# A change to a kernel

A Trainium2 kernel in Tile for eight cores. Each change is traced through the code before it is run; then its result is given, and at the end why.

## The inputs

From the reference program:

~~~python
D_MODEL = 1024
BATCH = 1
SEQ = 2048
DEPTH = 1
M_HEADS = 4
M_DH = D_MODEL // 8
M_W = M_HEADS * M_DH
M_CHUNK = 64
CONV_K = 4
F_HEADS = 8
F_DH = D_MODEL // 16
F_W = F_HEADS * F_DH
Q_BLOCK = 128
D_MIX = M_W + F_W
EPS = 1e-6
SPLITS = (M_W, M_W, M_W, M_W, M_W, M_HEADS, M_HEADS,
          F_W, F_W, F_W, F_W, F_HEADS)
SPLIT_IDX = [int(s) for s in np.cumsum(SPLITS)[:-1]]
D_IN = int(sum(SPLITS))
kernel_name = "hymba_mlstm_fox_adaln_layer"
_drawn_inputs = setup_float32
def setup_float32(seed: int = 0) -> dict:
    key = jax.random.key(0)
    ks = jax.random.split(key, 16)
    f32 = jnp.float32
    x = jax.random.normal(ks[0], (BATCH, SEQ, D_MODEL), f32)
    c = jax.random.normal(ks[1], (BATCH, D_MODEL), f32)
    norm_g = 1.0 + 0.02 * jax.random.normal(ks[2], (DEPTH, D_MODEL), f32)
    w_ada = 0.5 * D_MODEL ** -0.5 * jax.random.normal(ks[3], (DEPTH, D_MODEL, 3 * D_MODEL), f32)
    b_ada = 0.02 * jax.random.normal(ks[4], (DEPTH, 3 * D_MODEL), f32)
    w_in = D_MODEL ** -0.5 * jax.random.normal(ks[5], (DEPTH, D_MODEL, D_IN), f32)
    conv_w = CONV_K ** -0.5 * jax.random.normal(ks[6], (DEPTH, CONV_K, 2 * M_W), f32)
    conv_b = 0.01 * jax.random.normal(ks[7], (DEPTH, 2 * M_W), f32)
    b_igate = 0.1 * jax.random.normal(ks[8], (DEPTH, M_HEADS), f32)
    b_fgate_m = (jnp.linspace(3.0, 6.0, M_HEADS, dtype=f32)[None, :]
                 + 0.1 * jax.random.normal(ks[9], (DEPTH, M_HEADS), f32))
    mlstm_norm_g = 1.0 + 0.02 * jax.random.normal(ks[10], (DEPTH, M_W), f32)
    b_fgate_f = (jnp.linspace(1.0, 5.0, F_HEADS, dtype=f32)[None, :]
                 + 0.1 * jax.random.normal(ks[11], (DEPTH, F_HEADS), f32))
    fox_qnorm_g = 1.0 + 0.02 * jax.random.normal(ks[12], (DEPTH, F_DH), f32)
    fox_knorm_g = 1.0 + 0.02 * jax.random.normal(ks[13], (DEPTH, F_DH), f32)
    w_out = D_MIX ** -0.5 * jax.random.normal(ks[14], (DEPTH, D_MIX, D_MODEL), f32)
    return {"x": x, "c": c, "norm_g": norm_g, "w_ada": w_ada, "b_ada": b_ada,
            "w_in": w_in, "conv_w": conv_w, "conv_b": conv_b, "b_igate": b_igate,
            "b_fgate_m": b_fgate_m, "mlstm_norm_g": mlstm_norm_g, "b_fgate_f": b_fgate_f,
            "fox_qnorm_g": fox_qnorm_g, "fox_knorm_g": fox_knorm_g, "w_out": w_out}
def setup_float32(seed=0):
    import zlib
    import numpy as np
    out = dict(_drawn_inputs(seed))
    spreads = {}
    factors = {'norm_g': 6.396,
     'b_ada': 2.937,
     'conv_b': 64.0,
     'b_igate': 64.0,
     'mlstm_norm_g': 29.023,
     'fox_qnorm_g': 8.0,
     'fox_knorm_g': 8.0}
    for name, (base, spread) in spreads.items():
        noise = np.random.default_rng([zlib.crc32(name.encode()), seed]).standard_normal(out[name].shape)
        drawn = base * np.exp(spread * noise) if base else spread * noise
        out[name] = __import__('jax').numpy.asarray(drawn.astype(out[name].dtype))
    for name, factor in factors.items():
        out[name] = (out[name] * factor).astype(out[name].dtype)
    return out
def setup_inputs():
    return {k: jnp.asarray(v).astype(jnp.bfloat16) for k, v in setup_float32(0).items()}
~~~

## The kernel

This version passes the check below. Parts that the changes do not touch are left out, as marked.

~~~python
import math
import concourse.bass as bass
from concourse import mybir
ACT = mybir.ActivationFunctionType
ALU = mybir.AluOpType
AX = mybir.AxisListType
BF = mybir.dt.bfloat16
F32 = mybir.dt.float32
P = 128
PAD = 4
GROUPS = [list(range(8))]
NEG = -1.0e30
EPS = 1e-6
LNS = math.log(1.0 / math.sqrt(128.0))
# ... lines 15 to 17 left out
def kernel(tc, ins, outs):
# ... lines 19 to 21 left out
    par = pid % 2
    hd = pid // 2
    V, S, G, T = nc.vector, nc.scalar, nc.gpsimd, nc.tensor
    from contextlib import ExitStack
    with ExitStack() as es:
        sb = es.enter_context(tc.sbuf_pool(name="sb", bufs=1))
        big = es.enter_context(tc.sbuf_pool(name="big", bufs=1))
        w1 = es.enter_context(tc.sbuf_pool(name="w1", bufs=1))
        xhp = es.enter_context(tc.sbuf_pool(name="xhp", bufs=2))
        q2p = es.enter_context(tc.sbuf_pool(name="q2p", bufs=16))
        wk = es.enter_context(tc.sbuf_pool(name="wk", bufs=2))
        ps = es.enter_context(tc.psum_pool(name="ps", bufs=2))
        ps1 = es.enter_context(tc.psum_pool(name="ps1", bufs=1))
        def mm_tile(name="mm"):
            return ps.tile([P, 512], F32, tag="mm", name=name)
        def s_tile(dt=F32, name="S"):
            return ps.tile([P, 2048 if dt == BF else 1024], dt, tag="S", name=name)
        def tp_tile(dt, name="tp"):
            return ps1.tile([P, 1024 if dt == BF else 512], dt, tag="tp", name=name)
        dinfo = mybir.DependencyInfo(mybir.DependencyClass.Sync, mybir.DependencyReason.DATA)
        rows = sb.tile([32, P], BF, name="rows")
        crows = sb.tile([16, P], BF, name="crows")
        wa = w1.tile([P, 8, 384], BF, tag="wa", name="wa")
# ... lines 45 to 51 stand in the diff
        gq = sb.tile([P, 64], BF, name="gq")
        gk = sb.tile([P, 64], BF, name="gk")
        gm_ = sb.tile([P, P], BF, name="gm_")
        gbb = sb.tile([P, 3], BF, name="gbb")
        gb = sb.tile([P, 3], F32, name="gb")
        xs = sb.tile([P, 4, 512], BF, name="xs")
        win = ins["w_in"][0].rearrange("(k p) c -> p k c", p=P)
        for h in range(2):
            nc.sync.dma_start(out=xo[:, h, :], in_=ins["x"][0, bass.ds(pid * 128 + 1024 * h, 128), :])
# ... lines 61 to 64 left out
        for s in range(4):
            nc.sync.dma_start(out=wf[:, :, 64 * s:64 * s + 64], in_=win[:, :, bass.ds(pid * 64 + 2568 + 512 * s, 64)])
        nc.sync.dma_start(out=wf[:, :, 256:257], in_=win[:, :, bass.ds(pid + 4616, 1)])
        nc.sync.dma_start(out=wf[:, :, 257:265], in_=win[:, :, 2560:2568])
        nc.sync.dma_start(out=gq[:], in_=ins["fox_qnorm_g"][0:1, :].broadcast_to([P, 64]))
        nc.sync.dma_start(out=gk[:], in_=ins["fox_knorm_g"][0:1, :].broadcast_to([P, 64]))
        for q in range(2):
            nc.sync.dma_start(out=crows[4 * q:4 * q + 4, :], in_=ins["conv_w"][0, :, bass.ds(hd * 128 + 512 * q, 128)])
            nc.sync.dma_start(out=crows[8 + q:9 + q, :], in_=ins["conv_b"][0:1, bass.ds(hd * 128 + 512 * q, 128)])
        nc.sync.dma_start(out=gbb[:, 0:1], in_=ins["b_fgate_f"][0:1, bass.ds(pid, 1)].broadcast_to([P, 1]))
        nc.sync.dma_start(out=gbb[:, 1:2], in_=ins["b_igate"][0:1, bass.ds(hd, 1)].broadcast_to([P, 1]))
        nc.sync.dma_start(out=gbb[:, 2:3], in_=ins["b_fgate_m"][0:1, bass.ds(hd, 1)].broadcast_to([P, 1]))
# ... lines 77 to 81 left out
        def mid_loads(dep):
            ld = after(dep)
            for s in range(2):
                ld(wqk[:, :, 128 * s:128 * s + 128], win[:, :, bass.ds(hd * 128 + 512 * s, 128)])
        def late_loads(dep):
            ld = after(dep)
            for s, o in enumerate((1024, 1536, 2048)):
                ld(wm[:, :, 128 * s:128 * s + 128], win[:, :, bass.ds(hd * 128 + o, 128)])
# ... lines 90 to 95 left out
        idf = sb.tile([P, P], F32, name="idf")
# ... lines 97 to 105 left out
        flag = sb.tile([P, 1], F32, name="flag")
        V.memset(ones[:], 1.0)
        V.memset(idf[:], 0.0)
        G.affine_select(out=idf[:], in_=idf[:], compare_op=ALU.not_equal, fill=1.0, base=0,
                        pattern=[[-1, P]], channel_multiplier=1)
# ... lines 111 to 130 left out
        def late(d, dep):
            tc.add_manual_dep(d.ins, dep.ins.name, dinfo, reason="not before it is needed")
# ... lines 133 to 141 left out
        def prep_c(h):
            tp = s_tile(BF, "tpx")
# ... lines 144 to 167 left out
        def bias_rows(c0, w, n, dst, na=2):
# ... lines 169 to 172 left out
        with tc.manual_schedule(engines={mybir.EngineType.PE, mybir.EngineType.Activation, mybir.EngineType.DVE}):
            V.tensor_copy(idb[:], idf[:])
            tp = tp_tile(BF)
# ... lines 176 to 190 left out
            tp = tp_tile(BF)
# ... lines 192 to 210 left out
            bfc = S.copy(Bf[:], bp[:, 0:265])
        more_constants()
        gqk = sb.tile([P, 64], F32, name="gqk")
        qa = sb.tile([P, 16, P], BF, name="qa")
        ka = w1.tile([P, 16, P], BF, tag="B", name="ka")
        late(G.memset(qa[:], 0.0), pows[1])
        late(G.memset(ka[:], 0.0), pows[1])
        G.memset(qa[:, :, 64:67], 1.0)
        G.memset(ka[:, :, 67:68], 1.0)
# ... lines 220 to 222 left out
        late(V.scalar_tensor_tensor(gqk[:], gq[:], 0.125, gk[:], ALU.mult, ALU.mult), bfc)
        def group_a(gi):
            u = us[gi]
            g4 = slice(gi * 4, gi * 4 + 4)
            if gi < 3:
                G.tensor_copy(ug[:, g4, 0:9], u[:, :, 256:265])
            sq = w1.tile([P, 4, P], F32, tag="Dm", name="sq")
            S.activation(sq[:], u[:, :, 0:128], ACT.Square)
            kg = wk.tile([P, 4, 64], F32, tag="kg", name="kg")
            G.tensor_tensor(kg[:], u[:, :, 64:128], gqk[:].unsqueeze(1).broadcast_to([P, 4, 64]), ALU.mult)
            rs = wk.tile([P, 8], F32, tag="rs", name="rs")
            V.tensor_reduce(rs[:], sq[:].rearrange("p r (a d) -> p (r a) d", a=2), AX.X, ALU.add)
            V.tensor_scalar(rs[:], rs[:], 1.0 / 64, EPS, ALU.mult, ALU.add)
            G.tensor_tensor(rs[:], rs[:], mhalf[:, 0:8], ALU.pow)
            G.tensor_copy(va[:, g4, 0:64], u[:, :, 128:192])
            tz = wk.tile([P, 4, 64], F32, tag="tz", name="tz")
            S.activation(tz[:], u[:, :, 192:256], ACT.Tanh, scale=0.5)
            V.scalar_tensor_tensor(sz[:, g4, :], tz[:], 1.0, u[:, :, 192:256], ALU.add, ALU.mult)
            return kg, rs
        def group_b(gi, kr):
            u = us[gi]
            g4 = slice(gi * 4, gi * 4 + 4)
            kg, rs = kr
            rsv = rs[:].rearrange("p (r a) -> p r a", a=2)
            V.tensor_tensor(qa[:, g4, 0:64], u[:, :, 0:64], rsv[:, :, 0:1].broadcast_to([P, 4, 64]), ALU.mult)
# ... lines 248 to 261 stand in the diff
        V.memset(ex[:], 0.0)
        cum = sb.tile([P, 2, 16], F32, name="cum")
        nf = sb.tile([P, 16], F32, name="nf")
        nf2 = sb.tile([P, 16], F32, name="nf2")
        def fox_pair(rt):
            pa = s_tile()
            for a in range(2):
                for k in range(8):
                    T.matmul(pa[:, a * 512:a * 512 + 265], hraw[:, (rt + a) // 8, (rt + a) % 8, k * P:(k + 1) * P],
                             wfs[:, k, 0:265], start=(k == 0), stop=(k == 7))
            if rt // 4 not in us:
                us[rt // 4] = wk.tile([P, 4, 266], F32, tag="u", name="u")
            V.tensor_tensor(us[rt // 4][:, rt % 4:rt % 4 + 2, 0:265],
                            pa[:].rearrange("p (a b) -> p a b", a=2)[:, :, 0:265],
                            Bf[:].unsqueeze(1).broadcast_to([P, 2, 265]), ALU.add)
        qkT = [None, None]
        wh = sb.tile([P, 10], F32, name="wh")
        dg = sb.tile([P, 8, P], BF, name="dg")
        bq = sb.tile([P, 2], F32, name="bq")
        bqf = sb.tile([P, 2], F32, name="bqf")
        Bm = sb.tile([P, 384], F32, name="Bm")
        bhl = sb.tile([2, 256], BF, name="bhl")
        bl2 = sb.tile([2, 2, 256], BF, name="bl2")
        ones2 = sb.tile([2, P], BF, name="ones2")
        def qk_fold():
            bp = ps1.tile([P, 512], F32, tag="O", name="bq_ps")
            for q in range(2):
                for k in range(8):
                    T.matmul(bp[:, 2 * q:2 * q + 2], wqk[:, k, q * P:(q + 1) * P], shb[:, k, :],
                             start=(k == 0), stop=(k == 7))
            V.tensor_reduce(bq[:], bp[:, 0:4].rearrange("p (a b) -> p a b", a=2), AX.X, ALU.add)
            V.tensor_scalar(bqf[:], bq[:], flag[:], None, ALU.mult)
        to = sb.tile([P, 8, P], F32, name="to")
        vm = sb.tile([P, 8, 132], BF, name="vm")
        gz = w1.tile([P, 8, P], F32, tag="wa", name="gz")
        gmh = sb.tile([P, P], F32, name="gmh")
        kn_ = sb.tile([P, 8, P], BF, name="kn_")
        V.memset(vm[:, :, 128:129], 1.0)
        V.memset(ones2[:], 1.0)
        uTs = [None, None]
        def own(r, k):
            return hown[:, r, k * P:(k + 1) * P]
        def qk_proj(q):
# ... lines 305 to 325 stand in the diff
            qkT[q] = qk_
            pend_ = []
            for h in range(2):
                pc = mm_tile()
                for t in range(4):
                    b0 = PAD - 3 + t + h * 512
                    T.matmul(pc[:], dg[:, 4 * q + t, :], uT[:, b0:b0 + 512], start=(t == 0), stop=(t == 3))
                    yield 0.26
                th = xhp.tile([P, 512], F32, tag="xh", name="th")
                S.activation(th[:], pc[:], ACT.Tanh, scale=0.5, bias=wh[:, 8 + q:9 + q])
                sv = wk.tile([P, 512], F32, tag="junk", name="sv")
                S.activation(sv[:], pc[:], ACT.Identity, scale=0.5, bias=wh[:, 8 + q:9 + q])
                pend_.append((h, th, sv))
            for h, th, sv in pend_:
                V.scalar_tensor_tensor(qk_[:, h * 512:(h + 1) * 512], th[:], 1.0, sv[:], ALU.add, ALU.mult)
        def v_proj():
            pa = s_tile()
            for r in range(8):
# ... lines 344 to 370 stand in the diff
        mv = sb.tile([P, 8, 2], F32, name="mv")
        hs = w1.tile([P, 8, P], F32, tag="wf", name="hs")
# ... lines 373 to 388 stand in the diff
                G.tensor_tensor(vwe[:, h4, 0:129], vm[:, h4, 0:129], we[:, h4].unsqueeze(2).broadcast_to([P, 4, 129]),
                                ALU.mult)
        ceb = sb.tile([P, 130], BF, name="ceb")
        V.memset(ceb[:, 129:130], 0.0)
        def end_mm():
            ce = ps1.tile([P, 512], F32, tag="O", name="ce")
            for j in range(8):
                T.matmul(ce[:, 0:129], kn_[:, j, :], vwe[:, j, 0:129], start=(j == 0), stop=(j == 7))
            V.tensor_copy(ceb[:, 0:129], ce[:, 0:129])
            cea = sb.tile([P, 8, 130], BF, name="cea")
            with tc.collective(replica_groups=GROUPS, shared_outs=[cea[:]], sems=1, stream="m") as cc:
                n0 = cc.remote_dma_broadcast_einops(cea[:], ceb[:], remote_sem=cc.sems[0], repeat="R p f -> S p R f")
                cc.wait_inc(cc.sems[0], n0, acquire=[cea[:]])
            return cea
        def vws_part():
            G.tensor_tensor(vws[:, :, 0:129], vm[:, 0:7, 0:129], wsj[:, 0:7].unsqueeze(2).broadcast_to([P, 7, 129]),
                            ALU.mult)
        def mlstm_prep(h4):
            mb = mm_tile()
# ... lines 408 to 431 stand in the diff
            for jj in range(4):
                cs = slice((j4 * 4 + jj) * P, (j4 * 4 + jj + 1) * P)
                T.matmul(sp[:, jj * P:(jj + 1) * P], kmT[:, cs], qT[:, cs], start=True, stop=True)
                yield 0.07
            s4 = slice(j4 * 4, j4 * 4 + 4)
            V.tensor_tensor(sts[:, s4, :], Wt[:, s4, :], sp[:].rearrange("p (a b) -> p a b", a=4), ALU.mult)
        def mlstm_c0(cea):
            V.tensor_scalar(C[:], cea[:, bass.ds(hd * 2, 1), 0:129].rearrange("p a b -> p (a b)"), flag[:], None, ALU.mult)
# ... lines 440 to 456 stand in the diff
            V.bn_stats(bs[:], hs[:, j, :])
            V.bn_aggr(mv[:, j, :], bs[:])
            V.scalar_tensor_tensor(hs[:, j, :], hs[:, j, :], mv[:, j, 0:1], gz[:, j, :], ALU.subtract, ALU.mult)
        def m4(z):
            c4 = slice(z * 4, z * 4 + 4)
            V.scalar_tensor_tensor(dn[:, c4], nms[:, c4, 128], -1.0, em[:, c4], ALU.mult, ALU.max)
            V.tensor_tensor(dn[:, c4], dn[:, c4], nms[:, c4, 128], ALU.max)
            rc = sb.tile([P, 4], F32, name=f"rc{z}")
            V.reciprocal(rc[:], dn[:, c4])
            V.tensor_scalar(rc[:], rc[:], 0.5, None, ALU.mult)
            vv = sb.tile([P, 4], F32, name=f"vv{z}")
            V.tensor_tensor(vv[:], mv[:, c4, 1], rc[:], ALU.mult)
            V.tensor_tensor(vv[:], vv[:], rc[:], ALU.mult)
            V.tensor_scalar(vv[:], vv[:], EPS, None, ALU.add)
            G.tensor_tensor(vv[:], vv[:], mhalf[:, 0:4], ALU.pow)
            return rc, vv
        def m5(z, rv):
            rc, vv = rv
            V.tensor_tensor(vv[:], vv[:], rc[:], ALU.mult)
            for jj in range(4):
                jz = z * 4 + jj
                G.tensor_tensor(ym[z][:, 2 * jj:2 * jj + 2, :],
                                hs[:, jz, :].unsqueeze(1).broadcast_to([P, 2, P]),
                                vv[:, jj:jj + 1].unsqueeze(2).broadcast_to([P, 2, P]), ALU.mult)
# ... lines 481 to 488 left out
        def do_max(i):
            n = (i + 1) * P
            npair = 1 if n <= 1024 else 2
            res = qa[:, i, 67:68]
            if i == 0:
                sp_ = s_tile()
                T.matmul(sp_[:, 0:P], q1[:, 0:P], kT[:, 0:P], start=True, stop=False)
                T.matmul(sp_[:, 0:P], idb[:], maskS[:], start=False, stop=True)
                V.tensor_reduce(res, sp_[:, 0:P], AX.X, ALU.max, negate=True)
                yield 0.3
                return
            w = n // (2 * npair)
            mx = wk.tile([P, 2], F32, tag="mx", name="mx")
            for pr in range(npair):
                sp_ = s_tile()
                for h in range(2):
                    c0 = (2 * pr + h) * w
                    last = c0 + w == n
                    T.matmul(sp_[:, h * 512:h * 512 + w], q1[:, i * P:(i + 1) * P], kT[:, c0:c0 + w],
                             start=True, stop=not last)
                    if last:
                        T.matmul(sp_[:, h * 512 + w - P:h * 512 + w], idb[:], maskS[:], start=False, stop=True)
                V.tensor_reduce(res if npair == 1 else mx[:, pr:pr + 1],
                                sp_[:].rearrange("p (a b) -> p a b", a=2)[:, :, 0:w], AX.XY, ALU.max,
                                negate=(npair == 1))
                yield w / 480.0
            if npair == 2:
                V.tensor_reduce(res, mx[:], AX.X, ALU.max, negate=True)
        def do_q2(i):
            tq = tp_tile(BF)
            T.transpose(tq[:, 0:P], qa[:, i, :], idb[:])
            q2 = q2p.tile([P, P], BF, tag="q2", name="q2")
            S.copy(q2[:], tq[:, 0:P])
            q2s[i] = q2
# ... lines 523 to 526 left out
        def do_att(i):
# ... lines 528 to 532 left out
            for g in range(ngr):
                lo, hi = edges[g], edges[g + 1]
                st_ = s_tile()
                for jj in range(hi - lo):
                    j = lo + jj
                    T.matmul(st_[:, jj * P:(jj + 1) * P], kT[:, j * P:(j + 1) * P], q2[:],
                             start=True, stop=(j != i))
                    if j == i:
                        T.matmul(st_[:, jj * P:(jj + 1) * P], idb[:], maskT[:], start=False, stop=True)
                pt = wk.tile([P, 1024], BF, tag="pt", name="pt")
                S.activation(pt[:, 0:(hi - lo) * P], st_[:, 0:(hi - lo) * P], ACT.Exp)
                flush()
                def pv(lo=lo, hi=hi, pt=pt):
                    if lo == 0:
                        o_box.append(ps1.tile([P, 512], F32, tag="O", name="O"))
# ... lines 548 to 551 left out
                    if hi == nb:
                        rd = wk.tile([P, 1], F32, tag="rd", name="rd")
                        V.reciprocal(rd[:], o_[:, 64:65])
                        t = i % 4
                        V.scalar_tensor_tensor(yf[i // 4][:, 2 * t:2 * t + 2, :],
                                               o_[:, 0:64].unsqueeze(1).broadcast_to([P, 2, 64]), rd[:],
                                               sz[:, i, :].unsqueeze(1).broadcast_to([P, 2, 64]), ALU.mult, ALU.mult)
                pend.append(pv)
                yield 0.3 + 0.1 * (hi - lo)
# ... lines 561 to 563 left out
                                                    rearrange="R p S f -> S p R f")
                cc.wait_inc(cc.sems[0], n0, acquire=[yfr[q][:]])
        yT2 = w1.tile([P, 2, 8, P], BF, tag="xT", name="yT2")
        yTs = [yT2[:, 0], yT2[:, 1]]
        def finish_a(q):
            tp_ = tp_tile(BF)
# ... lines 570 to 576 stand in the diff
            for h in range(4):
                T.transpose(tp_[:, h * P:(h + 1) * P], yfr[q][:, 2 * h:2 * h + 2, :].rearrange("p a b -> p (a b)"),
                            idb[:])
# ... lines 580 to 586 stand in the diff
            V.tensor_tensor(ob[:], xs[:, q, :], po[:], ALU.add)
            if q == 0:
                obrs.append(big.tile([P, 4, 8, 512], BF, tag="big", name="obr"))
            obr = obrs[0][:, q]
            with tc.collective(replica_groups=GROUPS, shared_outs=[obr], sems=1, stream="o") as cc:
                n0 = cc.remote_dma_broadcast_einops(obr, ob[:], remote_sem=cc.sems[0], repeat="R p f -> S p R f")
# ... lines 593 to 596 left out
        queue = []
        def fill(t):
            while t > 0 and queue:
                try:
                    t -= next(queue[0])
                except StopIteration:
                    queue.pop(0)
        def drain():
            fill(1e9)
        with tc.manual_schedule(engines=engs):
            krs = {}
            for rt in range(0, 16, 2):
                fox_pair(rt)
                if rt % 4 == 2 and rt < 14:
                    krs[rt // 4] = group_a(rt // 4)
                if rt in (4, 8, 12):
                    group_b(rt // 4 - 1, krs[rt // 4 - 1])
                if rt == 4:
                    tp = tp_tile(BF)
                    T.transpose(tp[:, 0:10], crows[0:10, :], idb[0:10, 0:10])
                    S.copy(wh[:, 0:8], tp[:, 0:8])
# ... lines 618 to 623 stand in the diff
                        S.activation(wqk[:, k, :], wqk[:, k, :], ACT.Copy, scale=av[:, k:k + 1])
            bpm = ps1.tile([P, 512], F32, tag="O", name="bpm")
            bias_rows(0, wm, 384, bpm, 1)
            V.tensor_copy(ug[:, 12:16, 0:9], us[3][:, :, 256:265])
            for c, o in enumerate((slice(0, 1), bass.ds(hd + 1, 1), bass.ds(hd + 5, 1))):
                V.tensor_scalar(gt[:, c, :], ug[:, :, o].rearrange("p r o -> p (r o)"), gb[:, c:c + 1], None, ALU.add)
            gf = gt[:, 0:3:2, :]
            ab = sb.tile([P, 2, 16], F32, name="ab")
            V.scalar_tensor_tensor(ab[:], gf, -1.0, gf, ALU.mult, ALU.max)
            krs[3] = group_a(3)
            S.activation(ab[:], ab[:], ACT.Exp, scale=-1.0)
            S.activation(ab[:], ab[:], ACT.Ln, bias=1.0)
            S.copy(Bm[:], bpm[:, 0:384])
            for k in range(0, 8, 2):
                V.tensor_scalar(wm[:, k + 1, :], wm[:, k + 1, :], av[:, k + 1:k + 2], None, ALU.mult)
                if k == 2:
                    lf = sb.tile([P, 2, 16], F32, name="lf")
                    V.scalar_tensor_tensor(lf[:], gf, 0.0, ab[:], ALU.min, ALU.subtract)
                S.activation(wm[:, k, :], wm[:, k, :], ACT.Copy, scale=av[:, k:k + 1])
            queue.append(qk_proj(1))
            fill(2.2)
# ... lines 645 to 649 left out
            for a in range(2):
                V.tensor_tensor_scan(ex[:, a, 1:17], ones[:, 0:16], tot[:, 32 + 16 * a:48 + 16 * a], 0.0, ALU.mult, ALU.add)
            V.tensor_add(cum[:], tot[:, 0:32].rearrange("p (a b) -> p a b", a=2), ex[:, :, 0:16])
            B_, I_ = cum[:, 1, :], gt[:, 1, :]
            gmn = sb.tile([P, 16], F32, name="gmn")
            V.tensor_tensor(gmn[:], I_, B_, ALU.subtract)
            V.tensor_scalar(nf[:], cum[:, 0, :], -1.0, None, ALU.mult)
            G.tensor_copy(bhl[:], Bm[0:2, 128:384])
            G.tensor_tensor(bl2[:, 0, :], Bm[0:2, 128:384], bhl[:], ALU.subtract)
            G.tensor_scalar(bl2[:, 1, :], bl2[:, 0, :], idf[0:2, 1:2], None, ALU.mult)
            G.tensor_scalar(bhl[:], bhl[:], idf[0:2, 0:1], None, ALU.mult)
            G.tensor_tensor(bl2[:, 0, :], bhl[:], bl2[:, 1, :], ALU.add)
            G.tensor_copy(bl2[:, 1, :], bl2[:, 0, :])
            group_b(3, krs[3])
            V.tensor_copy(ka[:, :, 64], nf[:])
            V.tensor_tensor(nf2[:], nf[:], ka[:, :, 64], ALU.subtract)
# ... lines 666 to 672 stand in the diff
            grow = sb.tile([16, P], F32, name="grow")
# ... lines 674 to 680 stand in the diff
            tmx = sb.tile([1, 16], F32, name="tmx")
# ... lines 682 to 688 stand in the diff
            pre = sb.tile([P, 17], F32, name="pre")
            V.tensor_copy(pre[:], tp[:, 0:17])
            V.tensor_scalar(sc0[:], sc0[:], tp[0:16, 32:33], None, ALU.max)
            ownt = sb.tile([P, 3, 8], F32, name="ownt")
            preO = sb.tile([P, 9], F32, name="preO")
# ... lines 694 to 777 stand in the diff
                        m5(0, rv[0])
                    if s_ == 9:
# ... lines 780 to 795 stand in the diff
                    while i not in q2s:
                        yield -1
                    yield from do_att(i)
# ... lines 799 to 826 stand in the diff
~~~

## The check

Each version is built for the chip and then run in the instruction-level simulator with its race detector on. The run must end, and the outputs must be finite and agree with the reference within bounds. A version can fail by a data race, a semaphore race, a deadlock, NaN or inf, wrong values, a read of memory that it has not written, or a refusal by the build. The simulator fills memory that was never written with NaN and refuses most reads of bytes that still belong to an earlier tile. Tile gives a tile its slot at its first write; tiles of one tag take their slots in the order in which the code first writes them, while other ready work may be reordered; a deadlock over slots is found when the kernel is built.

## Change 1, to the kernel above

~~~diff
--- before.py
+++ after.py
@@ -45,7 +45,7 @@
         xo = w1.tile([P, 2, 1024], BF, tag="A", name="xo")
         wf = w1.tile([P, 8, 266], BF, tag="wf", name="wf")
         wm = sb.tile([P, 8, 384], BF, name="wm")
-        wqk = sb.tile([P, 8, 256], BF, name="wqk")
+        wqk = w1.tile([P, 8, 256], BF, tag="wqk", name="wqk")
         wo = sb.tile([P, 8, 512], BF, name="wo")
         hraw = big.tile([P, 2, 8, 1024], BF, tag="big", name="hraw")
         hown = sb.tile([P, 8, 1024], BF, name="hown")
@@ -248,14 +248,14 @@
             V.tensor_tensor(ka[:, g4, 0:64], kg[:], rsv[:, :, 1:2].broadcast_to([P, 4, 64]), ALU.mult)
         kT = sb.tile([P, 2048], BF, name="kT")
         q1 = sb.tile([P, 2048], BF, name="q1")
-        def aug_transpose(dst, src, g2):
+        def aug_transpose(dst, src, g2, dve=False):
             tp_ = ps.tile([P, 1024], BF, tag="mm", name="tpa")
             for r in range(8):
                 T.transpose(tp_[:, r * P:(r + 1) * P], src[:, g2 * 8 + r, :], idb[:])
-            if g2:
-                V.tensor_copy(dst[:, 1024:2048], tp_[:])
+            if dve:
+                V.tensor_copy(dst[:, g2 * 1024:(g2 + 1) * 1024], tp_[:])
             else:
-                S.copy(dst[:, 0:1024], tp_[:])
+                S.copy(dst[:, g2 * 1024:(g2 + 1) * 1024], tp_[:])
         V.memset(va[:, :, 64:65], 2.0)
         gt = sb.tile([P, 3, 16], F32, name="gt")
         ex = sb.tile([P, 2, 17], F32, name="ex")
@@ -305,21 +305,27 @@
             if uTs[0] is None:
                 uTs[0] = w1.tile([P, 2, PAD + 1024], BF, tag="A", name="uT")
             uT = uTs[0][:, q, :]
-            pp = mm_tile()
+            pp = ps1.tile([P, 512], F32, tag="O", name="pp")
             for k in range(8):
                 T.matmul(pp[:, 0:PAD], wqk[:, k, q * P:(q + 1) * P], hraw[:, 0, 7, k * P + P - PAD:(k + 1) * P],
                          start=(k == 0), stop=(k == 7))
             yield 0.15
-            pa = s_tile()
+            big_ = s_tile() if q == 1 else None
+            parts = []
             for h4 in range(2):
+                pa = big_[:, h4 * 512:h4 * 512 + 512] if q == 1 else mm_tile()[:]
                 for k in range(8):
-                    T.matmul(pa[:, h4 * 512:h4 * 512 + 512], wqk[:, k, q * P:(q + 1) * P],
+                    T.matmul(pa, wqk[:, k, q * P:(q + 1) * P],
                              hown[:, h4 * 4:h4 * 4 + 4, k * P:(k + 1) * P], start=(k == 0), stop=(k == 7))
                     yield 0.26
-                if h4 == 0:
+                parts.append((h4, pa))
+                if q == 1 and h4 == 0:
+                    continue
+                if h4 == 1 and q == 1 or h4 == 0:
                     S.activation(uT[:, 0:PAD], pp[:, 0:PAD], ACT.Identity, scale=flag[:], bias=bqf[:, q:q + 1])
-                S.activation(uT[:, PAD + h4 * 512:PAD + (h4 + 1) * 512], pa[:, h4 * 512:h4 * 512 + 512], ACT.Identity,
-                             bias=bq[:, q:q + 1])
+                while parts:
+                    h_, pa_ = parts.pop(0)
+                    S.activation(uT[:, PAD + h_ * 512:PAD + (h_ + 1) * 512], pa_, ACT.Identity, bias=bq[:, q:q + 1])
         def qk_conv(q):
             uT = uTs[0][:, q, :]
             qk_ = sb.tile([P, 1024], BF, name=f"qk{q}")
@@ -344,27 +350,25 @@
                 for k in range(8):
                     T.matmul(pa[:, r * P:(r + 1) * P], own(r, k), wm[:, k, 0:P], start=(k == 0), stop=(k == 7))
                     yield 0.066
-                if r % 4 == 3:
-                    V.tensor_tensor(vm[:, r - 3:r + 1, 0:P], pa[:, (r - 3) * P:(r + 1) * P].rearrange("p (a b) -> p a b", a=4),
-                                    Bm[:, 0:P].unsqueeze(1).broadcast_to([P, 4, P]), ALU.add)
-        def oz_proj(r4):
-            pa = s_tile()
-            for b in range(2):
-                T.matmul(pa[:, b * 512:b * 512 + 512], ones2[:], bl2[:].rearrange("p a b -> p (a b)"), start=True, stop=False)
-                for a in range(2):
-                    c0 = b * 512 + a * 256
-                    for k in range(8):
-                        T.matmul(pa[:, c0:c0 + 256], own(r4 * 4 + b * 2 + a, k), wm[:, k, P:384],
-                                 start=False, stop=(a == 1 and k == 7))
-                        yield 0.13
-            pv_ = pa[:].rearrange("p (a b) -> p a b", a=4)
-            rs_ = slice(r4 * 4, r4 * 4 + 4)
-            tz = w1.tile([P, 4, P], F32, tag="Dm", name="tzm")
+            for h in range(2):
+                V.tensor_tensor(vm[:, 4 * h:4 * h + 4, 0:P], pa[:, h * 512:h * 512 + 512].rearrange("p (a b) -> p a b", a=4),
+                                Bm[:, 0:P].unsqueeze(1).broadcast_to([P, 4, P]), ALU.add)
+        def oz_proj(r2):
+            pa = mm_tile()
+            T.matmul(pa[:], ones2[:], bl2[:].rearrange("p a b -> p (a b)"), start=True, stop=False)
+            for a in range(2):
+                for k in range(8):
+                    T.matmul(pa[:, a * 256:a * 256 + 256], own(r2 * 2 + a, k), wm[:, k, P:384],
+                             start=False, stop=(a == 1 and k == 7))
+                    yield 0.13
+            pv_ = pa[:].rearrange("p (a b) -> p a b", a=2)
+            rs_ = slice(r2 * 2, r2 * 2 + 2)
+            tz = wk.tile([P, 2, P], F32, tag="tzm", name="tzm")
             S.activation(tz[:], pv_[:, :, P:256], ACT.Tanh, scale=0.5)
             S.activation(to[:, rs_, :], pv_[:, :, 0:P], ACT.Tanh, scale=0.5)
+            S.activation(to[:, rs_, :], to[:, rs_, :], ACT.Identity, bias=1.0)
             V.scalar_tensor_tensor(gz[:, rs_, :], tz[:], 1.0, pv_[:, :, P:256], ALU.add, ALU.mult)
-            S.activation(to[:, rs_, :], to[:, rs_, :], ACT.Identity, bias=1.0)
-            G.tensor_tensor(gz[:, rs_, :], gz[:, rs_, :], gmh[:].unsqueeze(1).broadcast_to([P, 4, P]), ALU.mult)
+            G.tensor_tensor(gz[:, rs_, :], gz[:, rs_, :], gmh[:].unsqueeze(1).broadcast_to([P, 2, P]), ALU.mult)
         ymr = [sb.tile([P, 8, P], BF, name=f"ymr{z}") for z in range(2)]
         ym = [sb.tile([P, 8, P], BF, name=f"ym{z}") for z in range(2)]
         dn = sb.tile([P, 8], F32, name="dn")
@@ -373,16 +377,20 @@
         Wt = w1.tile([P, 8, P], F32, tag="wfs", name="Wt")
         nms = w1.tile([P, 8, 132], F32, tag="B", name="nms")
         C = sb.tile([P, 129], F32, name="C")
-        vwe = sb.tile([P, 8, 132], BF, name="vwe")
-        vws = sb.tile([P, 7, 132], BF, name="vws")
+        vw2 = wk.tile([P, 16, 132], BF, tag="u", name="vw2")
+        vwe, vws = vw2[:, 0:8], vw2[:, 8:15]
         sts = w1.tile([P, 8, P], BF, tag="A", name="sts")
-        cbs = sb.tile([P, 8, 132], BF, name="cbs")
+        cbs = wk.tile([P, 8, 132], BF, tag="u", name="cbs")
         cus = w1.tile([P, 7, 129], F32, tag="xT", name="cus")
+        wq2 = w1.tile([P, 2, 1024], BF, tag="wqk", name="wq2")
+        wrow = wq2[:, 0, :].rearrange("p (a b) -> p a b", a=8)
+        qp = wq2[:, 1, :]
+        preL = sb.tile([P, 9], F32, name="preL")
         def kn_part():
             tp = tp_tile(BF)
             for j in range(8):
                 T.transpose(tp[:, j * P:(j + 1) * P], qkT[1][:, j * P:(j + 1) * P], idb[:])
-            V.tensor_copy(kn_[:], tp[:].rearrange("p (a b) -> p a b", a=8))
+            S.copy(kn_[:], tp[:].rearrange("p (a b) -> p a b", a=8))
         def vw_part():
             for h in range(2):
                 h4 = slice(4 * h, 4 * h + 4)
@@ -408,24 +416,25 @@
             for jj in range(4):
                 T.matmul(mb[:, jj * P:(jj + 1) * P], sel[:, h4 * 4 + jj, :], Mrow[:], start=True, stop=True)
                 yield 0.26
+            for jj in range(4):
+                j = h4 * 4 + jj
+                S.activation(wrow[:, j, :], mb[:, jj * P:(jj + 1) * P], ACT.Exp, scale=-1.0, bias=preL[:, j:j + 1])
             Dm = w1.tile([P, 4, P], F32, tag="Dm", name="Dm")
             V.tensor_tensor(Dm[:], maskL[:].unsqueeze(1).broadcast_to([P, 4, P]),
                             mb[:].rearrange("p (a b) -> p a b", a=4), ALU.subtract)
             for jj in range(4):
                 j = h4 * 4 + jj
                 S.activation(Wt[:, j, :], Dm[:, jj, :], ACT.Exp, bias=gO[:, j:j + 1])
+            G.tensor_tensor(qp[:, h4 * 512:h4 * 512 + 512], qkT[0][:, h4 * 512:h4 * 512 + 512],
+                            wrow[:, h4 * 4:h4 * 4 + 4, :].rearrange("p a b -> p (a b)"), ALU.mult)
         def mlstm_cu():
-            cu = s_tile()
-            for j in range(6):
-                c0 = (j // 3) * 512 + (j % 3) * 129
-                T.matmul(cu[:, c0:c0 + 129], kn_[:, j, :], vws[:, j, 0:129], start=True, stop=True)
-                yield 0.07
-            S.copy(cus[:, 0:6, :].rearrange("p (a b) c -> p a (b c)", a=2),
-                   cu[:].rearrange("p (a b) -> p a b", a=2)[:, :, 0:387])
-            cu = mm_tile()
-            T.matmul(cu[:, 0:129], kn_[:, 6, :], vws[:, 6, 0:129], start=True, stop=True)
-            yield 0.07
-            S.copy(cus[:, 6, :], cu[:, 0:129])
+            for j0 in (0, 3, 6):
+                n_ = min(3, 7 - j0)
+                cu = mm_tile()
+                for jj in range(n_):
+                    T.matmul(cu[:, jj * 129:jj * 129 + 129], kn_[:, j0 + jj, :], vws[:, j0 + jj, 0:129], start=True, stop=True)
+                yield 0.07 * n_
+                S.copy(cus[:, j0:j0 + n_, :].rearrange("p a b -> p (a b)"), cu[:, 0:n_ * 129])
         def mlstm_st(j4):
             qT, kmT = qkT
             sp = mm_tile()
@@ -440,17 +449,14 @@
             V.tensor_copy(cbs[:, 0, 0:129], C[:])
         def mlstm_c(j):
             V.scalar_tensor_tensor(C[:], C[:], dec[:, j:j + 1], cus[:, j, :], ALU.mult, ALU.add)
-            V.tensor_copy(cbs[:, j + 1, 0:129], C[:])
+            S.copy(cbs[:, j + 1, 0:129], C[:])
         def m1(j):
             cs = slice(j * P, (j + 1) * P)
             nm = mm_tile()
-            T.matmul(nm[:, 132:261], qkT[0][:, cs], cbs[:, j, 0:129], start=True, stop=True)
-            T.matmul(nm[:, 0:129], sts[:, j, :], vm[:, j, 0:129], start=True, stop=True)
+            T.matmul(nm[:, 0:129], sts[:, j, :], vm[:, j, 0:129], start=True, stop=False)
+            T.matmul(nm[:, 0:129], qp[:, cs], cbs[:, j, 0:129], start=False, stop=True)
             S.copy(nms[:, j, 0:129], nm[:, 0:129])
-            return nm
-        def m2(j, nm):
-            V.scalar_tensor_tensor(nms[:, j, 0:129], nm[:, 132:261], wint[:, j:j + 1], nms[:, j, 0:129],
-                                   ALU.mult, ALU.add)
+        def m2(j):
             G.tensor_tensor(hs[:, j, :], to[:, j, :], nms[:, j, 0:128], ALU.mult)
         def m3(j):
             bs = wk.tile([P, 6], F32, tag="bs", name="bs")
@@ -570,7 +576,7 @@
             yT = yTs[q % 2]
             for h in range(4):
                 T.transpose(tp_[:, h * P:(h + 1) * P], ymr[q % 2][:, 2 * h + q // 2, :], idb[:])
-            V.tensor_copy(yT[:, 0:4, :], tp_[:, 0:512].rearrange("p (a b) -> p a b", a=4))
+            S.copy(yT[:, 0:4, :], tp_[:, 0:512].rearrange("p (a b) -> p a b", a=4))
         def finish(q):
             tp_ = tp_tile(BF)
             yT = yTs[q % 2]
@@ -580,7 +586,7 @@
             po = mm_tile()
             for k in range(4):
                 T.matmul(po[:], yT[:, k, :], wo[:, k, :], start=(k == 0), stop=False)
-            V.tensor_copy(yT[:, 4:8, :], tp_[:, 0:512].rearrange("p (a b) -> p a b", a=4))
+            S.copy(yT[:, 4:8, :], tp_[:, 0:512].rearrange("p (a b) -> p a b", a=4))
             for k in range(4, 8):
                 T.matmul(po[:], yT[:, k, :], wo[:, k, :], start=False, stop=(k == 7))
             ob = sb.tile([P, 512], BF, name=f"ob{q}")
@@ -618,6 +624,8 @@
                     S.mul(wh[:, 8:10], tp[:, 8:10], 0.5)
                     for c in range(8):
                         S.activation(dg[:, c, :], idb[:], ACT.Copy, scale=wh[:, c:c + 1])
+                if rt == 8:
+                    aug_transpose(q1, qa, 0)
                 if rt == 10:
                     qk_fold()
                     for k in range(8):
@@ -666,7 +674,7 @@
             V.tensor_copy(ka[:, :, 65], nf2[:])
             V.tensor_tensor(ka[:, :, 66], nf2[:], ka[:, :, 65], ALU.subtract)
             queue.append(v_proj())
-            fill(1.3)
+            fill(0.8)
             tp = tp_tile(F32)
             T.transpose(tp[0:16, 0:P], gmn[:], idf[:])
             sc0 = sb.tile([16, P], F32, name="sc0")
@@ -674,7 +682,8 @@
             V.tensor_copy(grow[:], tp[0:16, 0:P])
             V.tensor_tensor_scan(sc0[:], grow[:], grow[:], 0.0, ALU.max, ALU.max)
             S.activation(tab[:, 0:1], tab[:, 0:1], ACT.Tanh)
-            fill(1.2)
+            fill(0.8)
+            aug_transpose(kT, ka, 0)
             tp = tp_tile(F32)
             T.transpose(tp[0:1, 0:16], sc0[:, P - 1:P], idf[0:16, 0:16])
             prow = sb.tile([1, 17], F32, name="prow")
@@ -682,7 +691,8 @@
             V.memset(prow[:], 0.0)
             V.tensor_copy(tmx[:], tp[0:1, 0:16])
             V.tensor_tensor_scan(prow[:, 1:17], tmx[:], tmx[:], 0.0, ALU.max, ALU.max)
-            fill(0.8)
+            aug_transpose(kT, ka, 1)
+            fill(0.6)
             tp = tp_tile(F32)
             T.matmul(tp[:, 0:17], ones[0:1, :], prow[:], start=True, stop=True)
             T.transpose(tp[0:16, 32:33], prow[:, 0:16], idf[0:1, 0:1])
@@ -694,84 +704,89 @@
             gO, MO, BO = ownt[:, 0, :], ownt[:, 1, :], ownt[:, 2, :]
             V.tensor_copy(gO, gmn[:, bass.ds(par * 8, 8)])
             V.tensor_copy(preO[:], pre[:, bass.ds(par * 8, 9)])
+            V.tensor_copy(BO, cum[:, 1, bass.ds(par * 8, 8)])
             we = sb.tile([P, 8], F32, name="we")
             V.tensor_scalar(we[:], gO, preO[:, 8:9], None, ALU.subtract)
             S.activation(we[:], we[:], ACT.Exp)
-            V.tensor_copy(BO, cum[:, 1, bass.ds(par * 8, 8)])
-            fill(1.0)
+            fill(0.8)
             tp = tp_tile(F32)
             T.transpose(tp[:, 0:16], sc0[:], idf[0:16, 0:16])
             Mn = sb.tile([P, 16], F32, name="Mn")
             V.tensor_copy(Mn[:], tp[:, 0:16])
-            V.tensor_copy(MO, Mn[:, bass.ds(par * 8, 8)])
             wsj = sb.tile([P, 8], F32, name="wsj")
             V.tensor_tensor(wsj[:], gO, preO[:, 1:9], ALU.subtract)
+            V.tensor_copy(MO, Mn[:, bass.ds(par * 8, 8)])
             S.activation(wsj[:], wsj[:], ACT.Exp)
             dec = sb.tile([P, 8], F32, name="dec")
             V.tensor_tensor(dec[:], preO[:, 0:8], preO[:, 1:9], ALU.subtract)
+            V.tensor_scalar(preL[:], preO[:], LNS, None, ALU.add)
             S.activation(dec[:], dec[:], ACT.Exp)
+            aug_transpose(q1, qa, 1)
             drain()
-            aug_transpose(kT, ka, 0)
-            queue.append(qk_conv(1))
-            fill(1.0)
+            vw_part()
             tp = tp_tile(F32)
             T.transpose(tp[0:8, 0:P], MO, idf[:])
             Mrow = sb.tile([8, P], F32, name="Mrow")
             V.tensor_copy(Mrow[:], tp[0:8, 0:P])
-            vw_part()
-            drain()
-            aug_transpose(kT, ka, 1)
             em = sb.tile([P, 8], F32, name="em")
             V.tensor_tensor(em[:], BO, MO, ALU.add)
+            V.tensor_scalar(gmh[:], gm_[:], 0.5, None, ALU.mult)
             V.tensor_scalar(em[:], em[:], -1.0, 80.0, ALU.mult, ALU.min)
-            wint = sb.tile([P, 8], F32, name="wint")
-            V.tensor_tensor(wint[:], preO[:, 0:8], MO, ALU.subtract)
-            V.tensor_scalar(wint[:], wint[:], LNS, None, ALU.add)
-            V.tensor_scalar(gmh[:], gm_[:], 0.5, None, ALU.mult)
-            aug_transpose(q1, qa, 0)
-            queue.append(oz_proj(0))
-            fill(1.2)
-            kn_part()
-            fill(1.0)
-            cea = end_mm()
             S.activation(em[:], em[:], ACT.Exp)
-            S.activation(wint[:], wint[:], ACT.Exp)
-            drain()
-            aug_transpose(q1, qa, 1)
-            vws_part()
             gbc = sb.tile([P, 512], F32, name="gbc")
             gsel = sb.tile([P, 4], F32, name="gsel")
             V.tensor_copy(gsel[:], mod[:, bass.ds(par * 4 + 16, 4)])
-            queue.extend([qk_proj(0), do_max(0), do_max(1), do_max(2), mlstm_prep(0), do_max(3), mlstm_cu()])
-            fill(4.4)
-            gp = mm_tile()
-            for c in range(4):
-                T.matmul(gp[:, c * P:(c + 1) * P], gsel[:, c:c + 1].broadcast_to([P, P]), idf[:], start=True, stop=True)
-            V.tensor_copy(gbc[:], gp[:])
-            for k in range(4):
-                G.tensor_tensor(wo[:, k, :], wo[:, k, :], gbc[:], ALU.mult)
-            drain()
-            queue.extend([qk_conv(0), do_max(4), mlstm_prep(1), do_max(5), oz_proj(1)])
-            drain()
-            for i in range(3):
-                do_q2(i)
-            queue.extend([mlstm_st(0), do_max(6), mlstm_st(1), do_max(7)])
-            drain()
-            mlstm_c0(cea)
-            for i in range(3, 6):
-                do_q2(i)
+            done = set()
+            def wait(*keys):
+                while not done.issuperset(keys):
+                    yield -1
+            def p_stream():
+                yield from qk_conv(1)
+                done.add("conv1")
+                yield from oz_proj(0)
+                yield from qk_proj(0)
+                yield from oz_proj(1)
+                yield from qk_conv(0)
+                yield from mlstm_prep(0)
+                yield from mlstm_cu()
+                yield from mlstm_st(0)
+                done.add("st0")
+                yield from oz_proj(2)
+                yield from mlstm_prep(1)
+                yield from mlstm_st(1)
+                done.add("st1")
+                yield from oz_proj(3)
+                done.add("oz")
+                gp = mm_tile()
+                for c in range(4):
+                    T.matmul(gp[:, c * P:(c + 1) * P], gsel[:, c:c + 1].broadcast_to([P, P]), idf[:], start=True, stop=True)
+                    yield 0.26
+                S.copy(gbc[:], gp[:])
+                done.add("gbc")
+            def e_stream():
+                yield from wait("conv1")
+                yield 1.6
+                kn_part()
+                yield 1.4
+                cea = end_mm()
+                vws_part()
+                yield 6.0
+                mlstm_c0(cea)
+                done.add("c0")
             def m_stream():
-                nmt = {}
+                yield from wait("c0", "st0")
                 rv = {}
                 for s_ in range(11):
+                    if s_ == 4:
+                        yield from wait("st1", "oz")
+                    if 0 <= s_ - 2 < 8:
+                        m3(s_ - 2)
                     if s_ < 7:
                         mlstm_c(s_)
-                    if 0 <= s_ - 2 < 8:
-                        m3(s_ - 2)
                     if 0 <= s_ - 1 < 8:
-                        m2(s_ - 1, nmt.pop(s_ - 1))
+                        m2(s_ - 1)
                     if s_ < 8:
-                        nmt[s_] = m1(s_)
+                        m1(s_)
                     if s_ == 5:
                         rv[0] = m4(0)
                     if s_ == 6:
@@ -780,16 +795,21 @@
                         rv[1] = m4(1)
                     if s_ == 10:
                         m5(1, rv[1])
-                    if s_ in (1, 2, 7, 8):
-                        k = {1: 4, 2: 5, 7: 6, 8: 7}[s_]
-                        G.tensor_tensor(wo[:, k, :], wo[:, k, :], gbc[:], ALU.mult)
-                    yield 1.1
+                        done.add("m")
+                    yield 1.0
+            def w_stream():
+                yield from wait("gbc")
+                for k in range(8):
+                    G.tensor_tensor(wo[:, k, :], wo[:, k, :], gbc[:], ALU.mult)
+                    yield 2.5
+                done.add("wo")
             def x_stream():
-                for i in range(8, 16):
-                    yield from do_max(i)
-                    do_q2(i - 2)
-                    yield 0.2
-                do_q2(14)
+                for i in range(16):
+                    for c in do_max(i):
+                        yield 2.1 * c
+                    if i > 0:
+                        do_q2(i - 1)
+                yield 0.5
                 do_q2(15)
             def a_stream():
                 for i in range(16):
@@ -799,28 +819,24 @@
                     if i % 4 == 3:
                         flush()
                         exchange(i // 4)
-                    if i in (8, 10, 13):
-                        q = {8: 0, 10: 1, 13: 2}[i]
-                        while not mdone[0]:
-                            yield -1
+                    if i in (9, 11, 13):
+                        q = (i - 9) // 2
+                        yield from wait("m", "wo")
                         finish_a(q)
                         finish(q)
                     if i == 14:
                         finish_a(3)
                 finish(3)
-            mdone = [False]
-            streams = {"m": [m_stream(), 0.0], "x": [x_stream(), 0.0], "a": [a_stream(), 0.0]}
+            streams = [["p", p_stream(), 0.0, 2.0], ["e", e_stream(), 0.0, 1.0], ["x", x_stream(), 0.0, 1.0],
+                       ["m", m_stream(), 0.0, 1.0], ["w", w_stream(), 0.0, 1.0], ["a", a_stream(), 8.0, 1.3]]
             while streams:
-                nm_s = min(streams, key=lambda z_: streams[z_][1])
+                st_m = min(streams, key=lambda z_: z_[2])
                 try:
-                    dt_ = next(streams[nm_s][0])
+                    dt_ = next(st_m[1])
                 except StopIteration:
-                    del streams[nm_s]
-                    if nm_s == "m":
-                        mdone[0] = True
+                    streams.remove(st_m)
                     continue
                 if dt_ < 0:
-                    others = [v_[1] for k_, v_ in streams.items() if k_ != nm_s]
-                    streams[nm_s][1] = min(others) + 0.01
+                    st_m[2] = min([z_[2] for z_ in streams if z_ is not st_m]) + 0.05
                 else:
-                    streams[nm_s][1] += dt_
+                    st_m[2] += dt_ * st_m[3]
~~~

### Trace

1. The hunks in order:
 - `wqk` moves to `w1` tag "wqk".
 - `aug_transpose` picks its copy engine by `dve`.
 - `qk_proj` puts `pp` in `ps1` tag "O"; its `pa` is an "S" tile for q=1 and two "mm" tiles for q=0.
 - `v_proj` adds its bias after the loop. `oz_proj` works on row pairs in "mm", with `tz` in `wk` tag "tzm".
 - `vw2` and `cbs` take `wk` tag "u". `wq2` takes tag "wqk" and holds `wrow` and `qp`. `preL` is new.
 - `kn_part`, `mlstm_c` and the `finish` copies move to ACT.
 - `mlstm_prep` forms `wrow` and `qp`. `mlstm_cu` uses "mm". `m1` accumulates both products in one region. `m2` loses its PSUM operand.
 - The `aug_transpose` calls move earlier.
 - The tail becomes six time-ordered generator streams p, e, x, m, w, a.

2. Tag "wqk": is `wqk` still read when `wq2` is first written? `wqk` is 8*256*2 = 4096 bytes and `wq2` is 2*1024*2 = 4096. The last `wqk` reader is `qk_proj(0)`. The first `wq2` write is `S.activation(wrow[:, j, :], ...)` in `mlstm_prep(0)`, which `p_stream` runs after `qk_conv(0)`. The readers precede the writer, so the slot is released. Closed.

3. Tag "u", two slots: `us` tiles are 4*266*4 = 4256 bytes, `vw2` 16*132*2 = 4224, `cbs` 2112. `vw_part` runs after the drain, past `group_b(3, krs[3])`, so `us[2]` and `us[3]` have finished their printed readers. `vw2` takes one slot and `cbs`, first written in `mlstm_c0`, the other. Closed.

4. Is `preL` written before use? `V.tensor_scalar(preL[:], preO[:], LNS, None, ALU.add)` stands before the streams, and `mlstm_prep` reads columns 0..7 of 9. `qp` carries exp(pre + LNS - M), which `wint` applied after the product before. `m1` opens with `start=True, stop=False` and closes with `start=False` on the same 129 columns, so the sum is the same. GpSimd reads only SBUF in the new `qp` line and in `m2`. Closed.

5. `oz_proj`: the `ones2` matmul writes 512 columns with start, then both 256-column halves accumulate without start. The Trainium skill says a start clears the whole bank's bits and a later matmul without it adds where the bit is set, so both halves add to the bias. r2 = 0..3 covers rows 0..7; `oz_proj(2)` and `(3)` run before "oz" is added, and `m_stream` waits for "oz" at s_=4, where `m2(3)` reads row 3 and later steps read rows 4..7. Closed.

6. PSUM banks: "mm" 2, "S" 2*2 = 4, "tp" 1, "O" 1, total 8. The "O" tag has one slot, and in the streams it now serves `pp`, `ce` and the attention `O` tiles. Question: does any of them stay open across a yield while another is allocated?

7. `pp` stays open. For q=0 the code emits the 8 `pp` matmuls, `yield 0.15`, then 8 `pa` matmuls each with `yield 0.26`, and only then `S.activation(uT[:, 0:PAD], pp[:, 0:PAD], ...)`, the sole reader. Other streams can run in that interval, so the times matter.

8. The clock of p (factor 2.0): `qk_conv(1)` yields 8 times 0.26, so 8*0.52 = 4.16. `oz_proj(0)` yields 16 times 0.13, so 16*0.26 = 4.16, reaching 8.32. At 8.32 the p stream enters `qk_proj(0)` and emits the `pp` matmuls. The pad activation is emitted at 8.32 + 0.30 + 4.16 = 12.78. Thus "O" is held over 8.32 to 12.78 in code order.

9. The e stream: "conv1" is set at 4.16, so e leaves its wait near 4.2, reaches `kn_part` near 5.8 and `end_mm` near 7.2. `ce` is allocated, filled and copied in one stretch without a yield, before 8.32. No clash there.

10. The a stream starts at 8.0 with factor 1.3. Is it held by `while i not in q2s`? The x stream adds 0.63 for tile 0, then 0.28*(i+1) for i up to 7: 1.19, 2.03, 3.15, 4.55, 6.23, 8.19, 10.43. `do_q2(0)` runs at 1.19, and q2 tiles 0..4 exist by 8.0. So it is not held.

11. First trips of a: at 8.0 `do_att(0)` emits its score matmul and Exp; its `flush()` has nothing printed to run, and it appends `pv`. It yields 0.3 + 0.1 = 0.4, times 1.3 is 0.52, so a resumes at 8.52. `do_att(1)` emits its scores and Exp, then `flush()` runs `pv` of tile 0, which executes `o_box.append(ps1.tile([P, 512], F32, tag="O", name="O"))` and its matmuls. This comes after `pp` at 8.32 and before the pad activation at 12.78.

12. Can the pad activation go ahead of that PE wait? The O matmul of tile 0 needs the only "O" slot, so it waits for the release of `pp`, which needs the pad activation. At 8.52 + 0.65 = 9.17 `do_att(2)` emits score matmuls behind the waiting O matmul on PE, and an Exp on ACT that reads them. That Exp is ahead of the pad activation on ACT. The Trainium skill describes ACT as a strict FIFO, and says PE only pulls weight loads ahead while matmuls stay in program order.

13. The cycle: O matmul of tile 0 waits for the pad activation; the pad activation stands behind Exp of tile 2; that Exp waits for scores queued behind the O matmul. The `do_q2` copy emitted at 10.43 closes a second ring the same way. The tail runs under `tc.manual_schedule(engines=engs)`; the definition of `engs` is left out, but the printed earlier block names PE, Activation and DVE. If ACT were free to reorder, the pad activation could move up; the printed lines point to a fixed order.

14. Does 8.52 depend on left-out lines of `do_att`? A small shift keeps tile 0 or tile 1 inside a window of 4.46 units, in which several tiles pass.

15. The "mm" slots: `oz_proj(2)` holds one across yields while `m1` uses the other in one stretch, so no matching cycle appears. "S" tiles are taken and read within one stretch in x and a, and the p stream no longer holds one there.

16. Weighing: values, spaces and tag handovers close. The single "O" slot does not: `pp` of `qk_proj(0)` is open across yields while attention allocates from the same slot, and both the PE and ACT orders close the ring on every schedule with fixed order. The forecast is a slot deadlock, found when the kernel is built.

Verdict before the run: it deadlocks (chance of passing: 8 in 100).

### Result

The version deadlocked.

~~~text
concourse.bass_interp.DeadlockException: Deadlock detected!
Tile O_1049 (needed by I-1050, InstMatmult from kernel.py::556) is waiting for a slot of tag 'O' (without tag= or offset=, a tile's tag is its name) of pool 'ps1' (bufs=1); all of that tag's slots are held by pp_1034.
If the tiles on a line above must be live at the same time, raise bufs= for their tag or give some of them another tag.
Core 0, ins I-1052, InstReciprocal from kernel.py::560 deadlocked waiting for instruction I-1050, InstMatmult from kernel.py::556 to complete in instruction I-1052
Core 0, ins I-1053, InstTensorScalarPtr from kernel.py::562 deadlocked waiting for instruction I-1050, InstMatmult from kernel.py::556 to complete in instruction I-1053
Core 0, ins I-1053, InstTensorScalarPtr from kernel.py::562 deadlocked waiting for instruction I-1052, InstReciprocal from kernel.py::560 to complete in instruction I-1053
Core 0, ins I-1055, InstMatmult from kernel.py::318 deadlocked waiting for instruction I-1050, InstMatmult from kernel.py::556 to start in instruction I-1055
Core 0, ins I-1056, InstMatmult from kernel.py::318 deadlocked waiting for instruction I-1055, InstMatmult from kernel.py::318 to start in instruction I-1056
Core 0, ins I-1058, InstMatmult from kernel.py::544 deadlocked waiting for instruction I-1056, InstMatmult from kernel.py::318 to start in instruction I-1058
Core 0, ins I-1059, InstMatmult from kernel.py::544 deadlocked waiting for instruction I-1058, InstMatmult from kernel.py::544 to start in instruction I-1059
Core 0, ins I-1060, InstMatmult from kernel.py::544 deadlocked waiting for instruction I-1059, InstMatmult from kernel.py::544 to start in instruction I-1060
Core 0, ins I-1061, InstMatmult from kernel.py::547 deadlocked waiting for instruction I-1059, In
~~~

## Trying a fix

Step 13 found it, on steps 7 to 12. `pp_1034` holds the one "O" slot that `O_1049` needs; I-1050 is likely the left-out matmul in `pv`, with `pa` matmuls (318) behind it. The message is cut. `pp` must be read before `qk_proj` first yields.

~~~diff
--- before.py
+++ after.py
@@ -310,4 +310,5 @@
                 T.matmul(pp[:, 0:PAD], wqk[:, k, q * P:(q + 1) * P], hraw[:, 0, 7, k * P + P - PAD:(k + 1) * P],
                          start=(k == 0), stop=(k == 7))
+            S.activation(uT[:, 0:PAD], pp[:, 0:PAD], ACT.Identity, scale=flag[:], bias=bqf[:, q:q + 1])
             yield 0.15
             big_ = s_tile() if q == 1 else None
@@ -322,6 +323,4 @@
                 if q == 1 and h4 == 0:
                     continue
-                if h4 == 1 and q == 1 or h4 == 0:
-                    S.activation(uT[:, 0:PAD], pp[:, 0:PAD], ACT.Identity, scale=flag[:], bias=bqf[:, q:q + 1])
                 while parts:
                     h_, pa_ = parts.pop(0)
~~~

`pp` is now written and read in one stretch, so its release waits for nothing behind the attention. `ce` near 7.2 and `pp` at 8.32 both precede the first `O` at 8.52, so an `O` tile left open across yields blocks neither. `bqf` is ready and tag "A" keeps its order. No space is added. The risk is a second fault in the tail that this deadlock hid; the other tags appear to close. Chance of passing: 77 in 100.

The patched version passed the check.

The run confirms that the early reader removes the deadlock and that no second fault shows; nothing ran on a chip. The patch cures the fault; the only printed part of the change that it gives up is the pad activation's place after the `pa` matmuls, which for q=1 the change had put after both halves. The move for q=1 was not tested alone. "must be read before `qk_proj` first yields" is too strong: by the code order, a reader emitted before the Exp of tile 2 would do. Placing I-1050 in `pv` rested on left-out lines.

## Why change 1 failed

The rule comes from code and message: with one slot and an engine order kept as written, the holder's last reader must not stand behind work that waits for the slot. In the starting kernel `pp` came from `mm_tile()`, and `fill(4.4)` finished `qk_proj(0)` before attention began, so no attention `O` tile could ask for its slot in between.

On a chip. The build stops while the instructions are being ordered, so no program exists and nothing reaches a chip.

The trace in hindsight. The forecast was right, and the cause is the one reported. Steps 7 to 13 decided it and hold, with step 12 foreseeing that tile 0's `O` would wait for `pp`. The two `pa` matmuls and then three score matmuls in the message fit the clock of steps 8 to 12.

Step 11 took the body of `flush()` from its use, and step 13 took a fixed order from an unseen `engs`; the message bears out the first and the order on PE. It shows no ACT line. The patched version, which only moves the pad activation up in the code, is consistent with the ACT order. Step 14's doubt about left-out `do_att` lines is settled too. Step 13's second ring, through the `do_q2` copy at 10.43, has the same cause. The patched version lacks it, since its pad activation comes at 8.32.

To carry over. When a tile moves to a one-slot tag and its code is interleaved with other streams, compute when its last reader is emitted, and check whether another stream can request that tag and queue dependent work on the reader's engine first.
